# A change to a kernel

A Trainium2 kernel in raw Bass. Each change is traced through the code before it is run; then its result is given, and at the end why.

## The inputs

From the reference program:

~~~python
D_MODEL = 1024
BATCH = 1
SEQ = 256
DEPTH = 2
GRID_W = 64
CTX_LEN = 256
D_FF = 2816
MIX_W = D_MODEL
A_W = MIX_W // 2
B_W = MIX_W - A_W
GMLP_GROUPS = 4
GMLP_CH = A_W // GMLP_GROUPS
GMLP_CHUNK = 128
HGRN_HEADS = 4
HGRN_K = B_W // HGRN_HEADS
HGRN_V = B_W // HGRN_HEADS
HGRN_CHUNK = 64
IN_W = 2 * A_W + 5 * B_W
N_MOD = 9
EPS = 1e-6
POS_THETA = 10000.0
_first_inputs = first_inputs
_narrow_inputs = first_inputs
HEAD_DIM = 128
BLOCK = 128
NEG_INF = -1e30
RET_HEADS = D_MODEL // 256
RET_DK = 128
RET_DV = 256
RET_CHUNK = 128
RET_THETA = 10000.0
SWA_HEADS = D_MODEL // HEAD_DIM
SWA_KV_HEADS = 2
WINDOW = 128
T5_BUCKETS = 32
T5_MAX_DIST = 128
AX_HEADS = D_MODEL // HEAD_DIM
AX_KV_HEADS = 2
AX_THETA = 10000.0
D_FF_2 = 4 * D_MODEL
N_EVEN = (DEPTH + 1) // 2
N_ODD = DEPTH // 2
RET_Q = RET_HEADS * RET_DK
RET_V = RET_HEADS * RET_DV
SWA_Q = SWA_HEADS * HEAD_DIM
SWA_KV = SWA_KV_HEADS * HEAD_DIM
EVEN_IN = 2 * RET_Q + 2 * RET_V + SWA_Q + 2 * SWA_KV
def setup_inputs(seed=0):
    out = dict(first_inputs(seed))
    for name, value in second_inputs(seed + 1).items():
        if name != "x":
            out[name + "_2"] = value
    return out
def setup_inputs(seed=0):
    import zlib
    import numpy as np
    out = dict(_drawn_inputs(seed))
    spreads = {}
    factors = {'norm_mix_2': 3.181,
     'ret_norm_2': 8.0,
     'swa_q_norm_2': 8.0,
     'swa_k_norm_2': 8.0,
     'swa_sink_2': 8.0,
     't5_table_2': 4.087,
     'ax_q_norm_2': 8.0,
     'ax_k_norm_2': 8.0,
     'norm_mlp_2': 3.478}
    for name, (base, spread) in spreads.items():
        noise = np.random.default_rng([zlib.crc32(name.encode()), seed]).standard_normal(out[name].shape)
        drawn = base * np.exp(spread * noise) if base else spread * noise
        out[name] = __import__('jax').numpy.asarray(drawn.astype(out[name].dtype))
    for name, factor in factors.items():
        out[name] = (out[name] * factor).astype(out[name].dtype)
    return out
~~~

## The kernel

This version passes the check below. Parts that the changes do not touch are left out, as marked.

~~~python
from contextlib import ExitStack
import numpy as np
import concourse.bass as bass
from concourse import mybir
from concourse.alu_op_type import AluOpType as ALU
F32 = mybir.dt.float32
F32R = mybir.dt.float32r
U8 = mybir.dt.uint8
ACT = mybir.ActivationFunctionType
AXX = mybir.AxisListType.X
P = 128
D = 1024
KB = D // P
NL = 256
# ... lines 15 to 21 left out
LEVELS = 7
# ... lines 23 to 78 left out
    for this, after in zip(plan, plan[1:] + [dict(kind=None)]):
# ... lines 80 to 137 left out
class Tally:
    def __init__(self, eng):
        self.eng, self.n, self.squares = eng, {}, 0
    def at(self, sem):
        return self.n.get(id(sem), 0)
    def skip(self, sem, by=1):
        self.n[id(sem)] = self.at(sem) + by
    def take(self, sem, by=1):
        self.skip(sem, by)
        self.eng.wait_ge(sem, self.at(sem))
def build(nc, T):
    ctx = ExitStack()
    with ctx:
        base = [nc.sbuf_base + (-nc.sbuf_base) % 64]
        def place(name, shape, dt=F32, at=None):
            size = int(np.prod(shape[1:])) * (1 if dt == U8 else 4)
            if at is None:
                at = base[0]
# ... lines 156 to 158 left out
        def room(nbytes):
            at = base[0]
# ... lines 161 to 163 left out
        def sem(name):
            return ctx.enter_context(nc.semaphore(name))
        X = place("X", [P, KB, 512])
        aH, aG, aZ, aT = room(32768), room(32768), room(57344), room(8192)
        HH = place("HH", [P, KB, 512], F32R, aH)
        HL = place("HL", [P, KB, 512], F32R, aH + 16384)
# ... lines 170 to 172 left out
        WH = place("WH", [P, 2, KB, 256], F32R)
        WL = place("WL", [P, 2, KB, 256], F32R)
# ... lines 175 to 180 left out
        MC = place("MC", [P, 2, 8, P], F32R, aM)
        MEND = place("MEND", [P, 2, P], F32R, aM + 8192)
        MASK = place("MASK", [P, 8, P], U8)
        SMALL = place("SMALL", [P, 4, P])
        ident, ones, rot_ret, rot_ax = (SMALL[:, i, :] for i in range(4))
        PR = place("PR", [P, PRM_N])
        SC = place("SC", [P, KB, 2])
        MODS = place("MODS", [P, 9, KB, 2])
        MT = place("MT", [P, KB, 2])
        WS = place("WS", [P, 4, P])
# ... lines 191 to 205 left out
        V, I = Ztm[:, 0], Ztm[:, 3]
        KK = Ztm[:, 1:3]
        U, Q, OG = Zfm[:, 0], Zfm[:, 1], Zfm[:, 2]
        LF = [place("LF0", [P, 4, 512], F32, aZ), place("LF1", [P, 4, 512], F32, aZ + 32768)]
        GHI = place("GHI", [P, 2, 4, 512], F32R, aH)
        GLO = place("GLO", [P, 2, 4, 512], F32R, aH + 16384)
        E = [place("E0", [P, 8, P], F32, aZ), place("E1", [P, 8, P], F32, aZ + 4096)]
        KF = place("KF", [P, 2, 4, P], F32, aZ + 32768)
        KS = place("KS", [P, 4, P], F32, aZ + 32768 + 4096)
        KE = [place("KE0", [P, 4, P], F32, aZ + 32768 + 4096), place("KE1", [P, 4, P], F32, aZ + 32768 + 6144)]
        RSH = place("RSH", [P, 4, 512], F32, aZ)
        T8 = place("T8", [P, 4, 512], F32, aT)
        PS = place("PS", [P, 4, P], F32, aZ + 32768 + 6144)
        LK = place("LK", [P, LEVELS, P], F32, aT)
        RQ = place("RQ", [P, LEVELS, P], F32, aT + 3584)
        QHAT = place("QHAT", [P, 2, 2, P])
        STATE = [place("ST0", [P, 4, 4, P], F32, aG + 8192), place("ST1", [P, 4, 4, P], F32, aG + 16384 + 8192)]
        LB = [place("LBA", [P, 2, 2, 512], F32, aG + 8192), place("LBB", [P, 2, 2, 512], F32, aG + 16384 + 8192)]
        Z2 = place("Z2", [P, 36, NL], F32, aZ)
        VA = Z2[:, 8:16, :].rearrange("p (b c) t -> p b (c t)", b=2)
# ... lines 226 to 239 left out
        MODP = PSA[:, 7, 0:2 * ADA_UNITS]
        def bank(i):
            return PSA[:, i, :]
        scratch = nc.dram_tensor("scratch_bias", (HEADS, P * 513), F32, kind="Internal")
        w_landed = [sem("w_landed0"), sem("w_landed1")]
        hi_ready, lo_ready = sem("hi_ready"), sem("lo_ready")
        mm_done = sem("mm_done")
        bank_read = [sem("bank_read0"), sem("bank_read1")]
        ada_landed = [sem("ada_landed0"), sem("ada_landed1")]
        zada_landed, ada_done = [sem(f"zada_landed{i}") for i in range(7)], sem("ada_done")
        par_landed, sums_landed, x_landed = sem("par_landed"), sem("sums_landed"), sem("x_landed")
        hot_landed = sem("hot_landed")
        cond_ready = sem("cond_ready")
        t5_ready, brel_mm, brel_ready = sem("t5_ready"), sem("brel_mm"), sem("brel_ready")
        bias_stored, bias_landed = sem("bias_stored"), sem("bias_landed")
        x_ready = sem("x_ready")
        sq_ready, sq_used = sem("sq_ready"), sem("sq_used")
        var_ready, std_ready = sem("var_ready"), sem("std_ready")
        t_ready, hh_ready, h_ready = sem("t_ready"), sem("hh_ready"), sem("h_ready")
        gh_ready, gl_ready = sem("gh_ready"), sem("gl_ready")
        dve_chain, act_chain = sem("dve_chain"), sem("act_chain")
        dve_to_act, act_to_dve = sem("dve_to_act"), sem("act_to_dve")
        dve_to_pe, act_to_pe = sem("dve_to_pe"), sem("act_to_pe")
# ... lines 263 to 269 stand in the diff
        ke_ready, u_ready, state_ready = sem("ke_ready"), sem("u_ready"), sem("state_ready")
        mods_read = sem("mods_read")
        gate_made, gate_read = sem("gate_made"), sem("gate_read")
        block = ctx.enter_context(nc.Block())
        LO_CREDIT, BANK_CREDIT, GL_CREDIT = 4, 2, 2
        def repeat(eng, n, body, loop=True, first=0):
            if loop and n > first + 1:
                with eng.Fori(first, n) as i:
                    body(i)
            else:
                for i in range(first, n):
                    body(i)
        def streams(tokens):
            return [(0, slice(0, NL))] + ([(1, slice(NL, 2 * NL))] if tokens == 512 else [])
        def bc(ap, n):
# ... lines 285 to 302 left out
        CHAIN = [(0, 2, 3, False), (1, 3, 2, False), (0, 3, 0, True), (1, 2, 1, True), (0, 0, 1, True), (1, 1, 0, True)]
        @block.sync
        def _(sp):
# ... lines 306 to 378 left out
        def _(pe):
# ... lines 380 to 387 left out
            def ada_unit(u, buf, src):
                for kb in range(KB):
                    mm = pe.matmul(MODP[:, bass.ds(u * 2, 2)], src[:, buf, kb, :], SC[:, kb, :],
                                   start=(kb == 0), stop=(kb == KB - 1))
                mm.then_inc(ada_done, 1)
# ... lines 393 to 397 left out
            def fm_slot(slot, par, j, N, src_hi, src_lo, nk=KB, start=True, stop=True, each=None):
                for kb in range(nk):
# ... lines 400 to 402 left out
                    for m in range(2):
                        w = slice(P * m, P * m + P)
                        mm = three(bank(2 * par + m)[:, 0:N], WH[:, j, kb, w], WL[:, j, kb, w], src_hi(kb), src_lo(kb),
                                   start and kb == 0, stop and kb == nk - 1)
                return mm
            def tm_slot(slot, par, j, blocks, each=None):
                per = blocks // 2
                for r in range(per):
                    for kb in range(KB):
# ... lines 412 to 415 left out
                        for m in range(2):
                            tb = per * m + r
                            t = slice(P * tb, P * tb + P)
                            mm = three(bank(2 * par + m)[:, 256 * r:256 * r + 256], HH[:, kb, t], HL[:, kb, t],
# ... lines 420 to 426 left out
            def norm(ph):
                N = ph["tokens"]
# ... lines 429 to 440 left out
            def weights_phase(ph, normed, before):
# ... lines 442 to 452 left out
                def body(it):
                    for j in range(2):
# ... lines 455 to 459 left out
                        if tm:
                            mm = tm_slot(slot, j, j, tm, each)
                        elif kind == "down":
                            g_hi, g_lo = (G2H, G2L) if ph["gate"] is None else (GH, GL)
                            mm = fm_slot(slot, j, j, N, lambda kb: g_hi[:, kb, 0:N], lambda kb: g_lo[:, kb, 0:N],
                                         nk=ph["kin"], each=g_block if j == 0 else None)
                        else:
                            mm = fm_slot(slot, j, j, N, lambda kb: HH[:, kb, 0:N], lambda kb: HL[:, kb, 0:N], each=each)
                        mm.then_inc(mm_done, 1)
# ... lines 469 to 473 left out
                def body_of_two_slot_units(it):
                    for v in range(2):
                        pe.wait_ge(bank_read[v], it * 2 + (ph["unit"] + BANK_CREDIT))
                        for j in range(2):
                            mm = fm_slot(it * 4 + (ph["slot"] + 2 * v + j), v, j, NL, lambda kb: G2H[:, 8 * j + kb, :],
                                         lambda kb: G2L[:, 8 * j + kb, :], start=(j == 0), stop=(j == 1),
                                         each=(lambda kb: g_block(8 * j + kb)) if v == 0 else None)
                            mm.then_inc(mm_done, 1)
# ... lines 482 to 494 left out
            def spatial_gate(ph, i):
# ... lines 496 to 500 left out
                for g in ((0, 1, 2) if i == 4 else (3,)):
                    if g == 3:
                        pe.wait_ge(gate_read, ph["layer"] + 1)
                    for tb in range(ph["tokens"] // P):
                        mm = pe.matmul(bank(4 + g % 3)[:, P * tb:P * tb + P], V[:, tb, P * g:P * g + P], WS[:, g, :],
                                       start=True, stop=True)
                    mm.then_inc(pe_to_dve, 1)
            def mixer(ph):
                l = ph["layer"]
                tbs, N = (4, 512) if l == 0 else (2, 256)
                read_out(ph)
                def chain_args(i):
                    d, tb, _, _ = CHAIN[i]
# ... lines 514 to 516 left out
                    if i >= 2:
                        n.take(exp_ready)
                    pe.matmul(bank(b), MEND[:, d, :], GHI[:, d, tb, :], start=True, stop=False)
                    pe.matmul(bank(b), MEND[:, d, :], GLO[:, d, tb, :], start=False, stop=True)
                    one = slice(126, 128) if d == 0 else slice(0, 2)
                    for h in range(4):
                        c = slice(P * h, P * h + P)
                        out = bank(b + 1)[:, 2 * h:2 * h + 2]
                        pe.matmul(out, GHI[:, d, tb, c], MC[:, d, 7, one], start=True, stop=False)
                        mm = pe.matmul(out, GLO[:, d, tb, c], MC[:, d, 7, one], start=False, stop=True)
                    mm.then_inc(arg_ready, 1)
                def chain_update(i):
                    d, tb, _, _ = CHAIN[i]
                    if i >= 2:
                        n.take(state_ready)
                    n.take(ke_ready)
                    for h in range(4):
                        c = slice(P * h, P * h + P)
                        mm = pe.matmul(bank(3 * (i % 2) + 2)[:, c], KE[i % 2][:, h, :], I[:, tb, c], start=True, stop=True)
                    mm.then_inc(u_ready, 1)
                for i in range(len(CHAIN) + 1):
                    if i < len(CHAIN):
                        chain_args(i)
                    if i >= 1:
# ... lines 541 to 595 stand in the diff
                    column_sums(bank(h)[:, 0:N], N=N)
                n.skip(gl_ready, 8)
            def rotate(mat, blocks):
                for i in range(blocks // 2):
                    mm = pe.matmul(bank(i), mat, Z2[:, 2 * i:2 * i + 2, :], start=True, stop=True)
                mm.then_inc(pe_to_dve, 1)
            def retention(ph):
                rotate(rot_ret, 8)
                n.take(dve_to_pe)
                for h in range(4):
                    for s in range(2):
                        mm = pe.matmul(bank(4 + h)[:, NL * s:NL * s + NL], Z2[:, 4 + h, P * s:P * s + P], Z2[:, h, :],
                                       start=True, stop=True)
                    mm.then_inc(pe_to_dve, 1)
                for h in range(4):
                    n.take(dve_to_pe)
                    for e in range(2):
                        for s in range(2):
                            mm = pe.matmul(bank(h)[:, NL * e:NL * e + NL], VA[:, s, NL * h + P * e:NL * h + P * e + P],
                                           RP[:, h, NL * s:NL * s + NL], start=(s == 0), stop=(s == 1))
                    mm.then_inc(pe_to_act, 1)
                for h in range(4):
                    n.take(sq_ready)
                    for e in range(2):
                        mm = pe.matmul(bank(4 + h // 2)[:, NL * (h % 2):NL * (h % 2) + NL], ones,
                                       S2[:, n.squares % 2, NL * e:NL * e + NL], start=(e == 0), stop=(e == 1))
                    mm.then_inc(sq_used, 1)
                    n.squares += 1
                n.skip(gl_ready, 4)
            def attention(ph):
# ... lines 626 to 635 left out
                for h in range(HEADS):
                    for b in range(2):
                        mm = pe.matmul(bank(h)[:, NL * b:NL * b + NL], Z2[:, q0 + h, P * b:P * b + P],
                                       Z2[:, k0 + h // 4, :], start=True, stop=True)
                    if h % 4 == 3:
                        mm.then_inc(pe_to_dve, 1)
                n.take(dve_to_pe)
                for h in range(HEADS):
                    if h >= 4:
                        n.take(kf_ready)
                    for jb in range(2):
                        for b in range(2):
                            mm = pe.transpose(bank(h % 4)[:, NL * jb + P * b:NL * jb + P * b + P],
                                              SB_[:, h, b, P * jb:P * jb + P], ident)
                    mm.then_inc(kt_ready, 1)
                n.take(kf_ready, 4)
                for h in range(HEADS):
                    for jb in range(2):
                        mm = pe.matmul(bank(4 + h // 2)[:, NL * (h % 2):NL * (h % 2) + NL],
                                       Z2[:, v0 + jb, P * (h // 4):P * (h // 4) + P], PT[:, h, NL * jb:NL * jb + NL],
                                       start=(jb == 0), stop=(jb == 1))
                    if h % 2:
                        mm.then_inc(o_ready, 1)
# ... lines 659 to 696 left out
        def _(act):
            n = Tally(act)
            def link(ins):
                ins.then_inc(act_chain, 1)
                n.take(act_chain)
# ... lines 702 to 720 left out
            def norm(ph):
                N = ph["tokens"]
# ... lines 723 to 745 left out
            def ffn_up(ph):
                N = ph["tokens"]
                u0 = ph["unit"] + BANK_CREDIT
                def body(it):
# ... lines 750 to 754 left out
                    for m in range(2):
                        act.wait_ge(bank_read[1], it * 2 + (u0 + m + 1))
                        act.activation(blk(GH, it * 2 + m, slice(0, N)), T2[:, m, 0:N], ACT.Copy).then_inc(gh_ready, 1)
# ... lines 758 to 788 left out
            def w_in(ph):
# ... lines 790 to 792 left out
                for i in range(14):
                    after_slot(ph, i // 2, i % 2, 2)
                    j, which = i % 2, i // 2
                    for m in range(2):
                        b = bank(2 * j + m)
                        if which in (0, 2, 3, 4):
                            per = token_major(ph, i) // 2
                            out = Ztm[:, {0: 0, 2: 1, 3: 2, 4: 3}[which], per * m:per * m + per, 256 * j:256 * j + 256]
                            ins = act.activation(out, b[:, 0:256 * per].rearrange("p (a f) -> p a f", a=per),
                                                 ACT.Copy if which else ACT.Gelu_apprx_tanh)
                        else:
                            dst, f = {1: (U, ACT.Gelu_apprx_tanh), 5: (Q, ACT.Silu), 6: (OG, ACT.Silu)}[which]
# ... lines 805 to 807 left out
            def in_proj(ph):
                for i in range(ph["slots"]):
                    after_slot(ph, i // 2, i % 2, 2)
                    j = i % 2
                    for m in range(2):
                        b = bank(2 * j + m)[:, 0:NL]
                        if ph["kind"] == "in_even" and 4 <= i < 8:
                            ins = act.activation(VA[:, m, 256 * (i - 4):256 * (i - 3)], b, ACT.Copy)
                        else:
                            silu = ph["kind"] == "in_even" and 8 <= i < 12
                            ins = act.activation(Z2[:, 2 * i + m, :], b, ACT.Silu if silu else ACT.Copy)
                        ins.then_inc(bank_read[j], 1)
            def prepare(ph, i):
                l, N = ph["layer"], ph["tokens"]
                if i == 2:
                    vs = VS[:, 0:4 * (N // P)]
                    n.take(dve_to_act)
                    act.activation(vs, vs, ACT.Sqrt).then_inc(act_to_dve, 1)
                if i in (5, 6):
                    for g in ((0, 1) if i == 5 else (2, 3)):
                        n.take(dve_to_act)
                        act.activation(GH[:, g, 0:N], T2[:, g % 2, 0:N], ACT.Copy).then_inc(gh_ready, 1)
                if i == 7 and l == 1:
                    n.take(dve_to_act)
                    act.activation(LB[0][:], LB[0][:], ACT.Exp).then_inc(act_to_dve, 1)
                    n.take(dve_to_act)
                    act.activation(LB[1][:, :, 0, :], LB[1][:, :, 0, :], ACT.Ln).then_inc(act_to_dve, 1)
                    n.take(dve_to_act)
                    act.activation(LB[0][:, :, 1, :], LB[0][:, :, 1, :], ACT.Ln).then_inc(act_to_dve, 1)
                if i in (8, 9):
# ... lines 838 to 840 left out
                    link(act.activation(LF[d][:], KK[:, d], ACT.Abs))
                    link(act.activation(LF[d][:], LF[d][:], ACT.Exp, scale=-1.0))
                    act.activation(LF[d][:], LF[d][:], ACT.Ln, bias=1.0).then_inc(act_to_dve, 1)
                if i == 10:
                    for d in range(2):
                        n.take(dve_to_act)
                        act.activation(KK[:, d], KK[:, d], ACT.Exp).then_inc(act_to_dve, 1)
                if i in (11, 12) and l == 1:
                    n.take(dve_to_act)
                    link(act.activation(T8[:], T8[:], ACT.Exp))
                    act.activation(T8[:], T8[:], ACT.Ln, bias=1.0).then_inc(act_to_dve, 1)
            def mixer(ph):
                l = ph["layer"]
                tbs, N = (4, 512) if l == 0 else (2, 256)
                read_out(ph)
                for d in range(2):
                    n.take(dve_to_act)
                    act.activation(GHI[:, d], LF[d][:], ACT.Copy).then_inc(act_to_dve, 1)
                for i, (d, tb, _, _) in enumerate(CHAIN):
                    b = 3 * (i % 2)
                    n.take(arg_ready)
                    if i == 0:
                        n.take(dve_to_act)
                    if i >= 2:
                        n.take(u_ready)
                    one = 1 if d == 0 else 0
# ... lines 867 to 891 stand in the diff
                for h in range(4):
                    n.take(var_ready)
                    act.activation(RSH[:, h, 0:N], RSH[:, h, 0:N], ACT.Sqrt).then_inc(std_ready, 1)
                for h in range(4):
                    n.take(dve_to_act)
                    act.activation(GH[:, 4 + h, 0:N], T2[:, h % 2, 0:N], ACT.Copy).then_inc(gh_ready, 1)
            def retention(ph):
                act.wait_ge(bc_landed, 32)
                link(act.activation(LG[:, 1, :], LG[:, 0, :], ACT.Abs))
                link(act.activation(LG[:, 1, :], LG[:, 1, :], ACT.Exp, scale=-1.0))
                act.activation(LG[:, 1, :], LG[:, 1, :], ACT.Ln, bias=1.0).then_inc(act_to_dve, 1)
                n.take(dve_to_act)
                act.activation(DK[:], DK[:], ACT.Exp).then_inc(act_to_dve, 1)
                for h in range(4):
                    n.take(pe_to_act)
                    act.activation(RY[:, 2 * h:2 * h + 2, :], bank(h).rearrange("p (e t) -> p e t", e=2), ACT.Copy)\
                        .then_inc(act_to_dve, 1)
                    square(512, bank(h))
                n.take(dve_to_act)
                act.activation(RRS[:], RRS[:], ACT.Sqrt).then_inc(act_to_dve, 1)
                for i in range(4):
                    n.take(dve_to_act)
                    act.activation(G2H[:, 2 * i:2 * i + 2, :], RY[:, 2 * i:2 * i + 2, :], ACT.Copy).then_inc(gh_ready, 1)
            def attention(ph):
# ... lines 916 to 920 left out
                act.activation(RS10[:], RS10[:], ACT.Sqrt).then_inc(act_to_dve, 1)
                n.take(dve_to_act)
                if even:
                    act.activation(SM[:, 2, :], SM[:, 2, :], ACT.Exp)
                for h in range(HEADS):
                    for b in range(2):
                        i = 2 * h + b
                        ins = act.activation(SB_[:, h, b, :], SB_[:, h, b, :], ACT.Exp, bias=SM[:, 1, i:i + 1],
                                             accum_out=SM[:, 3, i:i + 1])
                ins.then_inc(act_to_dve, 1)
                for h in range(HEADS):
                    n.take(kt_ready)
                    act.activation(PT[:, h, :], bank(h % 4), ACT.Copy).then_inc(kf_ready, 1)
                for i in range(4):
                    n.take(o_ready)
                    act.activation(G2H[:, g0 + 2 * i:g0 + 2 * i + 2, :], bank(4 + i).rearrange("p (a t) -> p a t", a=2),
                                   ACT.Copy).then_inc(gh_ready, 1)
            def setup(ph):
                act.wait_ge(sums_landed, 16)
                act.activation(MC[:], SUMS[:, 0:2048].rearrange("p (d v t) -> p d v t", d=2, v=8), ACT.Copy)
                act.activation(MEND[:], SUMS[:, 2048:2304].rearrange("p (d t) -> p d t", d=2), ACT.Copy)
# ... lines 942 to 958 left out
        def _(dve):
            n = Tally(dve)
            def link(ins):
                ins.then_inc(dve_chain, 1)
                n.take(dve_chain)
# ... lines 964 to 987 left out
            def inverse_rms(src, dst, width, signal, ready):
                dve.tensor_scalar(dst, src, 1.0 / width, EPS, ALU.mult, ALU.add).then_inc(signal, 1)
                n.take(ready)
                link(dve.reciprocal(dst, dst))
            def norm(ph):
# ... lines 993 to 1020 left out
                dve.wait_ge(gl_ready, n.at(gl_ready))
# ... lines 1022 to 1056 left out
            def ffn_up(ph):
                N = ph["tokens"]
# ... lines 1059 to 1075 left out
            def mlp_up(ph):
                u0, g0, l0 = ph["unit"] + BANK_CREDIT, n.at(gh_ready), n.at(gl_ready)
                def body(it):
                    for j in range(2):
                        after_slot(ph, it, j, 2)
                        c = slice(256 * j, 256 * j + 256)
                        for m in range(2):
                            dve.wait_ge(bank_read[j], it * 2 + (u0 + m + 1))
                            dve.wait_ge(gl_ready, it * 4 + (l0 + 2 * j + m - 3))
                            dve.tensor_tensor(T2[:, m, c], S2[:, m, c], S2[:, m, c], ALU.mult).then_inc(dve_to_act, 1)
                        for m in range(2):
                            b = it * 4 + (2 * j + m)
                            dve.wait_ge(gh_ready, it * 4 + (g0 + 2 * j + m + 1))
                            rest(blk(G2L, b, slice(0, NL)), T2[:, m, c], blk(G2H, b, slice(0, NL))).then_inc(gl_ready, 1)
# ... lines 1090 to 1118 left out
            def prepare(ph, i):
                l, N = ph["layer"], ph["tokens"]
                tbs = N // P
                if i == 2:
# ... lines 1123 to 1129 left out
                    dve.tensor_tensor(v3, v3, cols(vs, P), ALU.mult).then_inc(dve_to_pe, 1)
                if i in (5, 6):
# ... lines 1132 to 1134 left out
                    for g in ((0, 1) if i == 5 else (2, 3)):
# ... lines 1136 to 1143 left out
                        dve.tensor_tensor(t, t, U[:, g, 0:N], ALU.mult).then_inc(dve_to_act, 1)
# ... lines 1145 to 1151 left out
                if i in (8, 9):
# ... lines 1153 to 1155 left out
                    dve.tensor_tensor(KK[:, d], LF[d][:], KK[:, d], ALU.subtract).then_inc(dve_to_act, 1)
                if i == 10:
                    n.take(act_to_dve, 2)
                if i in (10, 11, 12) and l == 1:
# ... lines 1160 to 1163 left out
                    if i < 12:
# ... lines 1165 to 1170 left out
                        link(dve.tensor_tensor(KK[:, d], KK[:, d], bc(LB[0][:, d, 0, :], 4), ALU.mult))
            def lower_bounds():
# ... lines 1173 to 1177 left out
                n.take(act_to_dve)
# ... lines 1179 to 1181 left out
                dve.tensor_tensor(p0, p0, a, ALU.mult)
                link(dve.tensor_tensor(p1, p1, a, ALU.mult))
                link(dve.tensor_tensor(b, p0, p1, ALU.add))
                link(dve.tensor_tensor(b, b, p0, ALU.subtract))
                dve.tensor_scalar(p0, b, -1.0, 1.0, ALU.mult, ALU.add)
                dve.tensor_scalar(a, b, TINY, None, ALU.max).then_inc(dve_to_act, 1)
                n.take(act_to_dve)
                link(dve.tensor_scalar(p1, b, 0.0, NEG, ALU.is_le, ALU.mult))
                link(dve.tensor_tensor(a, a, p1, ALU.add))
                dve.tensor_scalar(p1, p0, TINY, None, ALU.max).then_inc(dve_to_act, 1)
                n.take(act_to_dve)
                link(dve.tensor_scalar(b, p0, 0.0, NEG, ALU.is_le, ALU.mult))
                link(dve.tensor_tensor(b, b, p1, ALU.add))
            def mixer(ph):
                l = ph["layer"]
                tbs, N = (4, 512) if l == 0 else (2, 256)
                read_out(ph)
                dve.engine_nop().then_inc(dve_to_act, 2)
                for d in range(2):
                    n.take(act_to_dve)
                    rest(GLO[:, d], LF[d][:], GHI[:, d]).then_inc(dve_to_pe, 1)
                dve.engine_nop().then_inc(dve_to_act, 1)
                def decayed(i):
                    d, tb, _, _ = CHAIN[i]
                    n.take(exp_ready)
                    ke = KE[i % 2][:].rearrange("p h f -> p (h f)")
                    dve.tensor_tensor(ke, ke, KK[:, d, tb, :], ALU.mult).then_inc(ke_ready, 1)
                def update(i):
                    d, tb, into, enters = CHAIN[i]
                    n.take(u_ready)
                    b = bank(3 * (i % 2) + 2)
                    for h in range(4):
                        c = b[:, P * h:P * h + P]
                        if enters:
                            ins = dve.scalar_tensor_tensor(STATE[d][:, into, h, :], STATE[d][:, tb, h, :],
                                                           DEC[:, d, tb, h:h + 1], c, ALU.mult, ALU.add)
                        else:
                            ins = dve.tensor_copy(STATE[d][:, into, h, :], c)
                    ins.then_inc(state_ready, 1)
                    n.take(state_ready)
                decayed(0)
                for i in range(len(CHAIN)):
                    if i + 1 < len(CHAIN):
                        decayed(i + 1)
                    update(i)
                def halves(x, v):
                    return x.rearrange("p (a two m) -> p a two m", two=2, m=1 << v)
# ... lines 1229 to 1242 stand in the diff
                            for v in range(4 * half, min(4 * half + 4, LEVELS)):
                                if half:
                                    next(picks, None)
                                e = halves(E[d][:, v, :], v)
                                dve.tensor_tensor(halves(LK[:, v, :], v)[:, :, k_half, :], e[:, :, k_half, :],
# ... lines 1248 to 1255 stand in the diff
                def pick(step):
                    h = step % 4
                    b = 2 if h % 2 else 4
                    for v in range(8):
                        if v:
                            n.take(dve_chain)
# ... lines 1262 to 1278 stand in the diff
                n.take(sq_used, 4)
                for h in range(4):
                    dve.tensor_scalar(RSH[:, h, 0:N], bank(h)[:, 0:N], 1.0 / P, EPS, ALU.mult, ALU.add).then_inc(var_ready, 1)
                def head(h):
                    n.take(std_ready)
                    link(dve.reciprocal(RSH[:, h, 0:N], RSH[:, h, 0:N]))
                    if h >= 2:
                        dve.wait_ge(gl_ready, n.at(gl_ready) - 1)
                    t = T2[:, h % 2, 0:N]
                    gg = PRM["g_hgrn"] + 4 * l + h
                    link(dve.scalar_tensor_tensor(t, Q[:, h, 0:N], PR[:, gg:gg + 1], RSH[:, h, 0:N], ALU.mult, ALU.mult))
                    dve.tensor_tensor(t, t, OG[:, h, 0:N], ALU.mult).then_inc(dve_to_act, 1)
                def lower(h):
                    n.take(gh_ready)
                    rest(GL[:, 4 + h, 0:N], T2[:, h % 2, 0:N], GH[:, 4 + h, 0:N]).then_inc(gl_ready, 1)
# ... lines 1294 to 1299 left out
                dve.wait_ge(gl_ready, n.at(gl_ready))
            def rope(blocks, rot, c, s):
                n.take(pe_to_dve)
                z = Z2[:, 0:blocks, :]
                dve.tensor_tensor(rot[:], PSA[:, 0:blocks // 2, :].rearrange("p a (b t) -> p (a b) t", b=2),
                                  bc(TAB[:, s:s + NL], blocks), ALU.mult)
                link(dve.tensor_tensor(z, z, bc(TAB[:, c:c + NL], blocks), ALU.mult))
                dve.tensor_tensor(z, z, rot[:], ALU.add).then_inc(dve_to_pe, 1)
            def retention(ph):
                dve.wait_ge(tab_landed, 16)
                n.take(act_to_dve)
                link(dve.scalar_tensor_tensor(LG[:, 2, :], LG[:, 0, :], 0.0, LG[:, 1, :], ALU.min, ALU.subtract))
                for h in range(4):
                    link(dve.tensor_scalar(DK[:, h, :], TAB[:, 1024:1536], LG[:, 2, h:h + 1], None, ALU.mult))
                    ins = dve.scalar_tensor_tensor(DK[:, h, :], TAB[:, 1536:2048], LG[:, 2, 4 + h:5 + h], DK[:, h, :],
                                                   ALU.mult, ALU.add)
                ins.then_inc(dve_to_act, 1)
                rope(8, ROT8, 0, NL)
                n.take(act_to_dve)
                for h in range(4):
                    n.take(pe_to_dve)
                    dve.scalar_tensor_tensor(RP[:, h, :], bank(4 + h), float(P) ** -0.5, DK[:, h, :], ALU.mult, ALU.mult)\
                        .then_inc(dve_to_pe, 1)
                n.take(act_to_dve, 4)
# ... lines 1324 to 1326 left out
                inverse_rms(sums, rrs, 2 * P, dve_to_act, act_to_dve)
                for b in range(KB):
                    g = PRM["g_ret"] + b
                    ins = dve.scalar_tensor_tensor(RY[:, b, :], RY[:, b, :], PR[:, g:g + 1], RRS[:, b // 2, :],
                                                   ALU.mult, ALU.mult)
                link(ins)
                for i in range(4):
                    c = slice(2 * i, 2 * i + 2)
                    dve.tensor_tensor(RY[:, c, :], RY[:, c, :], Z2[:, 16 + 2 * i:18 + 2 * i, :], ALU.mult).then_inc(dve_to_act, 1)
                for i in range(4):
                    c = slice(2 * i, 2 * i + 2)
# ... lines 1338 to 1341 left out
            def attention(ph):
# ... lines 1343 to 1376 left out
                dve.tensor_scalar(SM[:, 1, :], SM[:, 0, :], -1.0, None, ALU.mult).then_inc(dve_to_act, 1)
# ... lines 1378 to 1381 left out
                dve.tensor_tensor(s16, s16, cols(SM[:, 4, :], NL), ALU.mult).then_inc(dve_to_pe, 1)
# ... lines 1383 to 1409 left out
def kernel(**inputs):
# ... lines 1411 to 1476 left out
    T = {k[3:]: nc.dram_tensor(k, v.shape, mybir.dt.from_np(v.dtype), kind="ExternalInput").ap() for k, v in arrays.items()}
    T["out"] = nc.dram_tensor("out_0", (D, NL), F32, kind="ExternalOutput").ap()
# ... lines 1479 to 1481 left out
~~~

## The check

Each version is built for the chip and then run in the instruction-level simulator with its race detector on. The run must end, and the outputs must be finite and agree with the reference within bounds. A version can fail by a data race, a semaphore race, a deadlock, NaN or inf, wrong values, a read of memory that it has not written, or a refusal by the build. The simulator fills memory that was never written with NaN and refuses most reads of bytes that still belong to an earlier tile. The race detector takes semaphore waits and drains, with what follows from them, as order. Queue order serves between TensorE's matmuls and transposes, except in the row-tile case below; on another engine it does not order a compute instruction's write after an earlier compute instruction's read, whatever the distance. It also counts as data races, when nothing orders them, two engines on one PSUM bank and 32-partition quadrant, reads included; two matmuls from different row tiles of one tiling mode into one bank and quadrant; and two Pool instructions in which different Q7 cores both read or both write the same 16 partitions, the cores being counted from each operand's start partition. A wait on an engine's compute instruction covers its earlier compute instructions. Most reads of SBUF or PSUM bytes last written under another tensor's name are refused, padding included.

## Change 1, to the kernel above

~~~diff
--- before.py
+++ after.py
@@ -263,7 +263,7 @@
         pe_to_dve, pe_to_act = sem("pe_to_dve"), sem("pe_to_act")
         ws_landed, lb_landed, tab_landed = sem("ws_landed"), sem("lb_landed"), sem("tab_landed")
         bc_landed, out_done = sem("bc_landed"), sem("out_done")
-        arg_ready, exp_ready, e_used = sem("arg_ready"), sem("exp_ready"), sem("e_used")
+        arg_ready, exp_ready = sem("arg_ready"), sem("exp_ready")
         lr_ready, lr_used = sem("lr_ready"), sem("lr_used")
         ps_ready, kt_ready, kf_ready = sem("ps_ready"), sem("kt_ready"), sem("kf_ready")
         o_ready, o_read = sem("o_ready"), sem("o_read")
@@ -541,55 +541,57 @@
                         chain_update(i - 1)
                 n.take(exp_ready, 2)
                 n.take(state_ready, 2)
-                for tb in range(tbs):
-                    t = slice(P * tb, P * tb + P)
-                    if tb:
-                        n.take(o_read)
+                def k_transposed(tb):
                     for d in range(2):
                         for h in range(4):
-                            mm = pe.transpose(bank(6 if d == 0 else 3)[:, P * h:P * h + P], KK[:, d, tb, P * h:P * h + P],
-                                              ident)
+                            mm = pe.transpose(bank(4 + d)[:, P * h:P * h + P], KK[:, d, tb, P * h:P * h + P], ident)
                         mm.then_inc(kt_ready, 1)
-                    def level_args(s):
-                        h, d = s // 2, s % 2
-                        if tb or s:
+                def level_args(step, half):
+                    tb, h = step // 4, step % 4
+                    c = slice(P * h, P * h + P)
+                    for d in range(2):
+                        if step or half:
                             n.take(exp_ready)
-                        c = slice(P * h, P * h + P)
-                        for half in range(2):
-                            r = MC[:, d, 4 * half:4 * half + 4, :]
-                            pe.matmul(bank(half), GHI[:, d, tb, c], r, start=True, stop=False)
-                            mm = pe.matmul(bank(half), GLO[:, d, tb, c], r, start=False, stop=True)
-                        mm.then_inc(arg_ready, 1)
-                    def scores(h):
-                        b = 2 if h % 2 else 4
-                        for v in range(LEVELS):
-                            if v % 4 == 0:
-                                n.take(lr_ready)
-                            mm = pe.matmul(bank(b + v // 4)[:, P * (v % 4):P * (v % 4) + P], LK[:, v, :], RQ[:, v, :],
-                                           start=True, stop=True)
-                            if v == 3:
-                                mm.then_inc(lr_used, 1)
-                        pe.matmul(bank(b + 1)[:, 3 * P:4 * P], KS[:, h, :], Q[:, h, t], start=True, stop=True)\
-                            .then_inc(lr_used, 1)
-                    def output(h):
-                        n.take(ps_ready)
-                        out = bank(6)[:, P * h:P * h + P]
-                        sides = [d for d in range(2) if (d, tb) not in ((0, 2), (1, 3))]
-                        pe.matmul(out, I[:, tb, P * h:P * h + P], PS[:, h, :], start=True, stop=False)
-                        for d in sides:
-                            mm = pe.matmul(out, STATE[d][:, tb, h, :], QHAT[:, h % 2, d, :], start=False,
-                                           stop=(d == sides[-1]))
-                        mm.then_inc(o_ready, 1)
-                    level_args(0)
-                    level_args(1)
-                    for h in range(4):
-                        if h < 3:
-                            level_args(2 * h + 2)
-                            level_args(2 * h + 3)
-                        scores(h)
-                        if h >= 1:
-                            output(h - 1)
-                    output(3)
+                        r = MC[:, d, 4 * half:4 * half + 4, :]
+                        pe.matmul(bank(d), GHI[:, d, tb, c], r, start=True, stop=False)
+                        pe.matmul(bank(d), GLO[:, d, tb, c], r, start=False, stop=True).then_inc(arg_ready, 1)
+                def scores(step, half):
+                    h, b = step % 4, (2 if step % 2 else 4)
+                    n.take(lr_ready)
+                    for v in range(4 * half, min(4 * half + 4, LEVELS)):
+                        mm = pe.matmul(bank(b + half)[:, P * (v % 4):P * (v % 4) + P], LK[:, v, :], RQ[:, v, :],
+                                       start=True, stop=True)
+                    if half:
+                        mm = pe.matmul(bank(b + 1)[:, 3 * P:4 * P], KS[:, h, :], Q[:, h, P * (step // 4):P * (step // 4) + P],
+                                       start=True, stop=True)
+                    mm.then_inc(lr_used, 1)
+                def output(step):
+                    tb, h = step // 4, step % 4
+                    if h == 0 and tb:
+                        n.take(o_read)
+                    n.take(ps_ready)
+                    out = bank(6)[:, P * h:P * h + P]
+                    sides = [d for d in range(2) if (d, tb) not in ((0, 2), (1, 3))]
+                    pe.matmul(out, I[:, tb, P * h:P * h + P], PS[:, h, :], start=True, stop=False)
+                    for d in sides:
+                        mm = pe.matmul(out, STATE[d][:, tb, h, :], QHAT[:, h % 2, d, :], start=False,
+                                       stop=(d == sides[-1]))
+                    mm.then_inc(o_ready, 1)
+                steps = 4 * tbs
+                k_transposed(0)
+                level_args(0, 0)
+                level_args(0, 1)
+                for step in range(steps):
+                    for half in range(2):
+                        if step + 1 < steps:
+                            level_args(step + 1, half)
+                        scores(step, half)
+                    if step:
+                        output(step - 1)
+                    if step % 4 == 3 and step + 1 < steps:
+                        k_transposed(step // 4 + 1)
+                output(steps - 1)
+                n.take(exp_ready)
                 n.take(exp_ready)
                 n.take(o_read)
                 for h in range(4):
@@ -867,25 +869,29 @@
                     act.activation(KE[i % 2][:], bank(b).rearrange("p (h f) -> p h f", h=4), ACT.Exp)
                     act.activation(DEC[:, d, tb, :], bank(b + 1)[:, one:8:2], ACT.Exp).then_inc(exp_ready, 1)
                 n.skip(u_ready, 2)
-                for tb in range(tbs):
+                def k_copy():
                     n.take(kt_ready, 2)
-                    act.activation(KF[:, 0], bank(6).rearrange("p (h f) -> p h f", h=4), ACT.Copy).then_inc(act_to_dve, 1)
-                    for s in range(8):
-                        n.take(arg_ready)
-                        if s >= 2:
-                            if s % 2:
-                                n.take(lr_ready, 2)
-                            else:
-                                n.take(e_used)
-                        for half in range(2):
-                            ins = act.activation(E[s % 2][:, 4 * half:4 * half + 4, :],
-                                                 bank(half).rearrange("p (v f) -> p v f", v=4), ACT.Exp)
-                        ins.then_inc(exp_ready, 1)
-                    n.take(e_used)
-                    n.take(lr_ready, 2)
+                    act.activation(KF[:, 0], bank(4).rearrange("p (h f) -> p h f", h=4), ACT.Copy).then_inc(act_to_dve, 1)
+                def copy_out(tb):
                     n.take(o_ready, 4)
                     act.activation(Q[:, :, P * tb:P * tb + P], bank(6).rearrange("p (h f) -> p h f", h=4), ACT.Copy)\
                         .then_inc(o_read, 1)
+                k_copy()
+                for step in range(4 * tbs):
+                    for half in range(2):
+                        if step % 4:
+                            n.take(lr_ready)
+                        for d in range(2):
+                            n.take(arg_ready)
+                            act.activation(E[d][:, 4 * half:4 * half + 4, :], bank(d).rearrange("p (v f) -> p v f", v=4),
+                                           ACT.Exp).then_inc(exp_ready, 1)
+                    if step % 4 == 3:
+                        n.take(lr_ready, 2)
+                        if step + 1 < 4 * tbs:
+                            k_copy()
+                    if step % 4 == 0 and step:
+                        copy_out(step // 4 - 1)
+                copy_out(tbs - 1)
                 n.take(o_read, tbs)
                 for h in range(4):
                     square(N, Q[:, h, 0:N])
@@ -1229,14 +1235,15 @@
                 def build(step, picks):
                     tb, h = step // 4, step % 4
                     q = Q[:, h, P * tb:P * tb + P]
-                    if step >= 2:
-                        n.take(o_ready)
-                    n.take(exp_ready, 2)
-                    for d in range(2):
-                        dve.tensor_tensor(QHAT[:, h % 2, d, :], E[d][:, 7, :], q, ALU.mult)
                     for half in range(2):
+                        n.take(exp_ready, 2)
                         if step >= 1:
                             n.take(lr_used)
+                        if half:
+                            if step >= 2:
+                                n.take(o_ready)
+                            for d in range(2):
+                                dve.tensor_tensor(QHAT[:, h % 2, d, :], E[d][:, 7, :], q, ALU.mult)
                         for d in range(2):
                             kf = KF[:, d, h, :]
                             k_half, q_half = (0, 1) if d == 0 else (1, 0)
@@ -1248,8 +1255,6 @@
                                                   halves(kf, v)[:, :, k_half, :], ALU.mult)
                                 ins = dve.tensor_tensor(halves(RQ[:, v, :], v)[:, :, q_half, :], e[:, :, q_half, :],
                                                         halves(q, v)[:, :, q_half, :], ALU.mult)
-                            if half and d == 0:
-                                ins.then_inc(e_used, 1)
                         ins.then_inc(lr_ready, 1)
                     for _ in picks:
                         pass
@@ -1262,17 +1267,20 @@
                         ins = dve.copy_predicated(PS[:, h, :], MASK[:, v, :], bank(b + v // 4)[:, P * (v % 4):P * (v % 4) + P])
                         ins.then_inc(dve_chain if v < 7 else ps_ready, 1)
                         yield
-                for tb in range(tbs):
+                def k_copy():
                     n.take(kt_ready, 2)
-                    link(dve.tensor_copy(KF[:, 1], bank(3).rearrange("p (h f) -> p h f", h=4)))
+                    link(dve.tensor_copy(KF[:, 1], bank(5).rearrange("p (h f) -> p h f", h=4)))
                     n.take(act_to_dve)
                     link(dve.tensor_tensor(KS[:], KF[:, 0], KF[:, 1], ALU.add))
-                    for h in range(4):
-                        step = 4 * tb + h
-                        build(step, pick(step - 1) if h else iter(()))
-                    dve.wait_ge(lr_used, n.at(lr_used) + 2)
-                    for _ in pick(4 * tb + 3):
-                        pass
+                k_copy()
+                for step in range(4 * tbs):
+                    build(step, pick(step - 1) if step else iter(()))
+                    if step % 4 == 3:
+                        dve.wait_ge(lr_used, n.at(lr_used) + 2)
+                        if step + 1 < 4 * tbs:
+                            k_copy()
+                for _ in pick(4 * tbs - 1):
+                    pass
                 n.skip(lr_used, 2)
                 n.skip(o_ready, 2)
                 n.take(o_read, tbs)
~~~

### Trace

1. Hunks in order.
 - Semaphore list: `e_used` is dropped.
 - PE: `k_transposed` writes banks 4 and 5 (formerly 6 and 3). `level_args(step, half)` writes bank d per direction and increments `arg_ready` per (half, d). `scores` is per half, banks 2,3 (odd step) or 4,5 (even step). `output` stays on bank 6. There is one extra `n.take(exp_ready)` at the tail.
 - ACT: `k_copy` reads bank 4; E is written per half; `copy_out(tb)` comes one step late.
 - DVE `build`: waits are per half, QHAT moves to half 1, `e_used` goes.
 - DVE driver: `k_copy` reads bank 5; picks run across blocks.

2. Counts per step. PE raises `arg_ready` 4 times and ACT takes 4. ACT raises `exp_ready` 4; DVE takes 2 per half, so 4. PE takes one `exp_ready` per `level_args` d iteration except at step 0 half 0: the first call (0,0) takes none, (0,1) takes two. With S steps, calls take 2(2S)-2 = 4S-2, and the tail takes 2, giving 4S. These agree. `lr_ready`: DVE 2 per step, PE takes 2 per step. ACT takes 1 per half for `step % 4` nonzero (6 per block) plus 2 at the block's end, so 8. Agreed. `lr_used`: PE 2 per step; DVE takes 2 per step from step 1, `n.skip(lr_used, 2)` finishes. Agreed. `o_ready`: DVE takes S-2 and skips 2; ACT takes 4 per tb.

3. Bank 0/1 reuse. `level_args(0,1)` at d=0 takes `exp_ready` #1, raised by ACT's Exp on bank 0 of half 0; d=1 takes #2, for bank 1. Later calls likewise follow the previous reader of bank d exactly: the k-th call's d=0 needs count 2k-1. Before step 0, PE took two `exp_ready` for the last chain DEC reads, `n.take(exp_ready, 2)`, so banks 0,1,3,4 had been read. The banks are clear.

4. E reuse. ACT at (step, half) overwrites E[d] half after `lr_ready`. At step 1 half 0 the take reaches 1, which is DVE's `lr_ready` for step 0 half 0. That instruction follows all DVE reads of E[.][0:4] in step 0. At half 1 the take reaches 2, covering v 4..6 and QHAT's read of E[d][:,7,:]. At step 3's end ACT takes two, so step 4 needs no wait: 6+2 = 8 = step 3's count. E is closed.

5. Does the first E write overlap older data? E0/E1 lie at aZ..aZ+8192, over V at Z start; those lines and the earlier use are unchanged, with ACT behind the same chain waits. KS and KE0 both lie at aZ+32768+4096, PS and KE1 at +6144. PE's reads of KE precede `u_ready`, which DVE took in `update` before `k_copy` and picks. KF is at aZ+32768, 4096 bytes; ACT writes KF[:,0] after `kt_ready`, as formerly. These close.

6. Banks 4 and 5 at `k_transposed(0)`. The last chain users: chain i odd uses banks 3,4,5 with i=5: update reads bank 5 on DVE. PE has taken `state_ready` by `n.take(state_ready, 2)`, the final two, covering bank 5's read and bank 2's. ACT's bank 4 read is covered by `exp_ready`. Closed.

7. `scores(0)` writes banks 4 and 5 after `n.take(lr_ready)`. ACT's read of bank 4 precedes DVE's `n.take(act_to_dve)` in `k_copy`, which precedes KS and build(0), so `lr_ready` 1 implies both reads of banks 4 and 5 are finished (DVE's copy is linked). Closed, including for the next tb: step 4 is even and again uses 4,5.

8. `k_transposed(1)` is issued at step 3 after `scores(3)` and `output(2)`. Banks 4,5 were last written by scores(2) and read by DVE `pick(2)`. `output(2)` takes `ps_ready` for step 2, raised by pick(2)'s last instruction at v=7. That covers v 0..7 reads of banks 4 and 5. So the transposes are ordered after pick(2). During pick(3), DVE reads banks 2 and 3; no clash.

9. KF rewrite. ACT `k_copy` after step 3 overwrites KF[:,0]. Readers are DVE builds of steps 0..3 (covered by `n.take(lr_ready, 2)` at step%4==3) and KS's addition, earlier on DVE. But the takes: at step 3 the two extra reach `lr_ready` 8. Closed. KF[:,1] is written by DVE after its own reads: does anything order DVE's write after its earlier read? The check says queue order does not. Before it DVE executes `dve.wait_ge(lr_used, n.at(lr_used) + 2)`, which PE raises after `lr_ready` of step 3; that signal implies build 3's reads finished. KS's PE reader, scores(3) half 1, is also covered by this `lr_used` value.

10. That value needs checking: after build(3), DVE has taken 2 per step for steps 1..3 = 6; plus 2 = 8 = scores(3) half 1. The wait does not record, so build(4) takes 7 and 8, right. In the last block it waits 4S before `pick`. In the middle, pick(3) now runs inside build(4): its reads of banks 2,3 need scores(3), `lr_used` 7 and 8, already waited for.

11. Picks inside build: `if half: next(picks, None)` is in the visible loop at half 1 only. In build(step) half 1 the take reaches 2·step, so scores(step-1) both halves are finished. Pick reads banks 2..5 of parity step-1. The remaining picks drain after `lr_ready`. Then scores(step+1) writes the same banks as scores(step-1): what orders it after pick(step-1)? PE runs `output(step-1)` at the end of iteration step, taking `ps_ready` for step-1, before `scores(step+1)`. Closed.

12. LK and RQ reuse. Single-buffered; half h of step writes v range after `lr_used` take: step 1 half 0 takes 1 = scores(0,0). Half 1 takes 2 = scores(0,1). Right. Each direction writes its own half of LK and RQ, unchanged.

13. PS[:,h] reuse across blocks. pick(4) writes PS[:,0] after output(0), whose read completed: DVE in build(5) takes `o_ready` 4 (steps 2..5), covering output(3). The Tally is per `step>=2`: build(2) takes 1 = output(0). pick(4) runs in build(5) after half 1's `o_ready` take. For pick(3) in build(4), PS[:,3] is first use. Closed. QHAT[h%2] at step needs output(step-2): take step-1 outputs at step, exact.

14. Deadlock question: does build(step) half 1 wait on output(step-2)? PE issues that at the end of iteration step-1, after scores(step-1), needing `ps_ready` step-2, raised in build(step-1). And iteration step-1 `level_args(step,1)` precedes. ACT: at step (half 1) needs `lr_ready` of step-1 half 1. PE `level_args(step+1, half 1)` takes `exp_ready` of step+1 half 0 Exp, on ACT needing `lr_ready` of step half 0; DVE gets there by `exp_ready` of step and `lr_used` of step-1. No circle.

15. Block boundary circle: ACT after step 3 does `k_copy`, needing `kt_ready` from `k_transposed(1)`, which PE issues after iteration 3. Iteration 3 includes `level_args(4,0)` and `level_args(4,1)`. The call (4,1) at d=0 takes `exp_ready` for Exp of (4,0) on bank 0. ACT runs (4,0) only after `k_copy()`. PE reaches `k_transposed(1)` only after `level_args(4,1)`. So ACT waits for `kt_ready` 3..4, PE waits for `exp_ready` of step 4.

16. Verify numbers without the chain offset. PE's `level_args(4,1)` is call index 9; it takes 17 at d=0. ACT raises 4 per step, 16 after step 3. The 17th comes from step 4 half 0, queued behind `n.take(kt_ready, 2)`. PE has raised only 2 `kt_ready`; attention uses and mixer offsets do not alter this. DVE has also reached `k_copy`, waiting for `kt_ready`. For tbs = 4 or 2, `step + 1 < steps` holds at step 3. No other raiser of `exp_ready` is active.

17. Finding: a certain circular wait at the first block boundary, on every schedule. Steps 3 to 14 show the memory accesses ordered, so no race comes earlier in the printed lines. The loop is expected to stop the run with PE, ACT and DVE each blocked.

Verdict before the run: it deadlocks (chance of passing: 4 in 100).

### Result

The version deadlocked.

~~~text
DeadlockException: Deadlock detected!
simulate(): machine quiescent with 46 timeline(s) still parked — deadlock:
  core 0 I-14726: parked on SemWait { wait: SyncWait { sync_type: semaphore, id: 155, ant_name: Some("kt_ready"), wait_mode: sem_ge_imm, wait_value: Some(4), wait_reg: None }, receive_overhead_ns: 8 }
  core 0 I-18498: parked on SemWait { wait: SyncWait { sync_type: semaphore, id: 153, ant_name: Some("lr_used"), wait_mode: sem_ge_imm, wait_value: Some(8), wait_reg: None }, receive_overhead_ns: 11 }
  core 0 I-23540: parked on SemWait { wait: SyncWait { sync_type: semaphore, id: 96, ant_name: Some("barrier_Pool_Activation_PE_DVE_SP_gather"), wait_mode: sem_ge_imm, wait_value: Some(4), wait_reg: None }, receive_overhead_ns: 8 }
  core 0 I-23583: parked on SemWait { wait: SyncWait { sync_type: semaphore, id: 103, ant_name: Some("lo_ready"), wait_mode: sem_ge_reg, wait_value: None, wait_reg: Some("SP_tmp_550") }, receive_overhead_ns: 0 }
  core 0 I-4626: parked on SemWait { wait: SyncWait { sync_type: semaphore, id: 151, ant_name: Some("exp_ready"), wait_mode: sem_ge_imm, wait_value: Some(23), wait_reg: None }, receive_overhead_ns: 29 }
[cut]
~~~

## Trying a fix

Steps 15 and 16 found it. ACT waits for `kt_ready` 4; PE for `exp_ready` 23, six chain increments plus 17; DVE for `lr_used` 8 from `scores(3, 1)`. The same slip recurs: `level_args(5, 1)` needs an Exp behind `copy_out(0)`, which needs the later `output(3)`.

~~~diff
--- before.py
+++ after.py
@@ -584,5 +584,5 @@
                 for step in range(steps):
                     for half in range(2):
-                        if step + 1 < steps:
+                        if step + 1 < steps and not (half and step % 4 == 3):
                             level_args(step + 1, half)
                         scores(step, half)
@@ -591,4 +591,5 @@
                     if step % 4 == 3 and step + 1 < steps:
                         k_transposed(step // 4 + 1)
+                        level_args(step + 1, 1)
                 output(steps - 1)
                 n.take(exp_ready)
@@ -890,5 +891,5 @@
                         if step + 1 < 4 * tbs:
                             k_copy()
-                    if step % 4 == 0 and step:
+                    if step % 4 == 1 and step > 1:
                         copy_out(step // 4 - 1)
                 copy_out(tbs - 1)
~~~

PE now raises `kt_ready` 4 before waiting for step 4's Exp, and `scores(3, 1)` releases DVE. `copy_out(0)` follows step 5's Exps, whose arguments precede `output(3)`; `output(4)` still takes `o_read` 1 afterwards. Every semaphore total stays unchanged, and the order of `exp_ready` takes is kept. The remaining risk is a race hidden by the deadlock or tied to a left-out line; the traced bank and buffer waits weigh against it. Chance of passing: 86 in 100.

The patched version passed the check.

The run confirms that the patched loops end and pass, across both boundary circles; it was not run on a chip. The patch cures the fault. It gives up a little lead: `level_args(4, 1)` now follows `scores(3, 1)`, `output(2)` and `k_transposed(1)`, and the copy-out comes a step later. Issuing `output` and the transposes ahead of the half-1 arguments could mend both circles. The `copy_out` hunk was not tested alone: the failing run stopped at the first circle, and the second is read from the code.

## Why change 1 failed

Each engine's waits run in its program order, so the deadlock follows from the printed lines. Before the change, each block drained first: PE issued `output(3)` and the next block's transposes before that block's first arguments, so neither ACT's copy of K nor its copy-out could wait on work behind them.

The second circle follows the same rule, one step further on. A copy-out placed ahead of an Exp must not need an `output` that PE issues after arguments waiting for that Exp.

A chip would hang too: the Trainium skill's page on debugging hangs lists unsatisfiable semaphore waits as a cause (not run).

The trace in hindsight. The verdict before the run was right, and steps 15 and 16 decided it by their count of `exp_ready`.

Step 16 is false in "DVE has also reached `k_copy`, waiting for `kt_ready`": DVE stops before that call, at the wait for `lr_used` 8, because `scores(3, 1)` was never issued.

Step 14 is false in "No circle": in step 4, ACT's `copy_out(0)` and PE's `level_args(5, 1)` wait on each other through `output(3)`. The patched version does not have this circle.

Step 10 is false in "it waits 4S": the last wait is 2(S-1)+2 = 2S.

Step 5 rested on left-out lines for the old users of E's space. The failing run never reached the later blocks; the patched version went through them and passed.

To carry over. When a software pipeline is carried across a block boundary, write out each engine's queue for the boundary step and the step after, and check that no early-issued wait depends on work that another engine has queued behind a wait for something this engine issues later.
